# A change to a kernel

A Trainium2 kernel in Tile. Each change is traced through the code before it is run; then its result is given, and at the end why.

## The reference

~~~python
import numpy as np
def setup_inputs():
    m, k, n = 4096, 4096, 4096
    return {
        "a": np.random.randn(m, k).astype(np.float32),
        "b": np.random.randn(k, n).astype(np.float32),
        "bias": np.random.randn(n).astype(np.float32),
    }
def reference(a: np.ndarray, b: np.ndarray, bias: np.ndarray) -> np.ndarray:
    return np.tanh(np.matmul(a, b) + bias)
import numpy as _np_drawn
_drawn = setup_inputs
def setup_inputs():
    _np_drawn.random.seed(43460892)
    return _drawn()
~~~

## The kernel

This version passes the check below.

~~~python
from contextlib import ExitStack
import concourse.bass as bass
import concourse.tile as tile
from concourse import mybir
from concourse._compat import with_exitstack
from concourse.bass import ds
P = 128
QP = 32
NB = 512
NCW = 2 * NB
T = 16
TB = 4
TP = T // 2
PLAIN = 3
WARM = 8
fp32 = mybir.dt.float32
fp16 = mybir.dt.float16
bf16 = mybir.dt.bfloat16
ADD = mybir.AluOpType.add
SUB = mybir.AluOpType.subtract
MUL = mybir.AluOpType.mult
TANH = mybir.ActivationFunctionType.Tanh
COPY = mybir.ActivationFunctionType.Copy
PRODUCTS = {
    0: ("m2", "s2", "b11"),
    2: ("m5", "s5", "b22"),
    4: ("m3", "a11", "d3"),
    5: ("m1", "s1", "d1"),
    6: ("m4", "a22", "d4"),
    8: ("m6", "s6", "e6"),
    10: ("m7", "s7", "e7"),
}
SLOTS = 7
LEAD = 3
FIRST = {0: 6, 2: 0, 4: 4, 5: 5, 6: 2, 8: 8, 10: 10}
LAST = (ds(0, 384), ds(384, 128))
TWICE = {1: ("m3", "m4"), 2: ("m3", "m4"), 3: ("m3", "m4")}
TWO = {"m3": ("a11", "d3", "c", 0), "m4": ("a22", "d4", "d", 1), "m6": ("s6", "e6", "w", None)}
STREAMED = (1, 2, 3)
STREAM = ((1, 1), (0, 0), "d3", "d4", "d1", "e7", "e6")
PLACE = {
    "m3": {"s2": 0, "s5": 1, "s1": 2, "s6": 3, "s7": 0},
    "m4": {"s2": 1, "s5": 2, "s1": 0, "s6": 3, "s7": 1},
    "m6": {"s2": 0, "s5": 2, "s1": 1, "s6": 3, "s7": 2},
}
OVER = {"e6": (0, 1), "e7": (1, 0)}
HALF = (ds(0, NB // 2), ds(NB // 2, NB // 2))
QUADS = ("a11", "a12", "a21", "a22")
ORDER = "ABCCBAABCCBAABCCBAABCCBA"
ROWS = {"A": (0, 1), "B": (2, 3), "C": (4, 5)}
CTILES = (("e7_2", "e6_2"), ("e7_3", "e6_3"))
@with_exitstack
def kernel_body(
    ctx: ExitStack,
    tc: tile.TileContext,
    a: bass.AP,
    b: bass.AP,
    bias: bass.AP,
    out: bass.AP,
):
    nc = tc.nc
    M, K = a.shape
    K2, N = b.shape
    assert (M, K, K2, N) == (4096, 4096, 4096, 4096)
    NC = N // NCW
    NP = M // (2 * P)
    KQ = K // 4
    singles = ctx.enter_context(tc.tile_pool(name="singles", bufs=1))
    bops = ctx.enter_context(tc.tile_pool(name="bops", bufs=1))
    quads = ctx.enter_context(tc.tile_pool(name="quads", bufs=2))
    sums = ctx.enter_context(tc.tile_pool(name="sums", bufs=3))
    wide = ctx.enter_context(tc.tile_pool(name="wide", bufs=8))
    temps = ctx.enter_context(tc.tile_pool(name="temps", bufs=2))
    outs = ctx.enter_context(tc.tile_pool(name="outs", bufs=3))
    psum = ctx.enter_context(tc.tile_pool(name="psum", bufs=1, space=bass.MemoryType.PSUM))
    dram = ctx.enter_context(tc.tile_pool(name="dram", bufs=1, space=bass.MemoryType.DRAM))
    ctx.enter_context(tc.manual_schedule())
    def tt(out_, in0, in1, op):
        nc.vector.tensor_tensor(out=out_, in0=in0, in1=in1, op=op)
    zeros = singles.tile([P, NB], fp16, name="zeros")
    ident = singles.tile([P, P], fp16, name="ident")
    scratch = [dram.tile([P, 4, T, P], fp16, name=f"scratch_{i}") for i in range(NP)]
    def bank(n, s, what):
        two = items[n][2] is not None
        if what == "w":
            return banks[5 + 2 * (n % 2)]
        if what == "z":
            return banks[4 + 2 * (n % 2) + (s if two else 0)]
        return banks[(0 if what == "d" else 2) + (s if two else n % 2)]
    items = []
    for c in range(NC):
        order = list(range(NP)) if c % 2 == 0 else list(range(NP - 1, -1, -1))
        duo = tuple(order[:2])
        if c > 0:
            items += [(c, duo, 0, True), (c, duo, 1, True)]
        items += [(c, (i,), None, False) for i in order[2 if c else PLAIN:-2]]
        duo = tuple(reversed(order[-2:]))
        if c < NC - 1:
            items += [(c, duo, 0, False), (c, duo, 1, False)]
        else:
            items += [(c, (i,), None, False) for i in order[-2:]]
    early = {*range(5, NP)}
    partner, twos, streams = {}, {}, {}
    for c in TWICE:
        alone = [
            n for n, item in enumerate(items)
            if item[0] == c and item[2] is None and (c > 1 or item[1][0] in early)
        ]
        alone = alone[: len(alone) // 2 * 2]
        partner.update(zip(alone[::2], alone[1::2]))
        twos.update({n: [i for i in TWICE[c] if i == "m3" or n > alone[1]] for n in alone})
        if c in STREAMED:
            streams[c] = alone[2 : -2 if c == NC - 1 else None : 2]
            for n in streams[c]:
                twos[n].append("m6")
                twos[n + 1].append("m6")
    second = {v: k for k, v in partner.items()}
    def by_two(n, what):
        return what in twos.get(n, ())
    def alters(n):
        return by_two(n, "m6") and items[n + 2][2] is not None
    def again(n):
        return items[n][3]
    def stays(n):
        return n + 2 < len(items) and items[n + 2][3]
    def natural(n):
        c, pairs, part, _ = items[n]
        return not again(n) and (c == 0 or (c == 1 and pairs[0] not in early))
    def kept(n):
        c, pairs, part, _ = items[n]
        return natural(n) and (c == 1 or pairs[0] in early)
    nat, aset = {}, {}
    def load_nat(n, r):
        c, pairs, part, _ = items[n]
        for u in range(2):
            if n < LEAD:
                tl = wide.tile([P, 4, KQ // 2], fp16, name="nat", tag="wide")
                for q in (0, 2, 1, 3):
                    src = a[ds((2 * pairs[0] + r) * P, P), ds(q * KQ + u * KQ // 2, KQ // 2)]
                    nc.gpsimd.dma_start(
                        out=tl[ds(q * QP, QP), :, :],
                        in_=src.rearrange("(mb p) k -> p mb k", p=QP),
                    )
            elif part is None:
                tl = wide.tile([P, 2, KQ], fp16, name="nat", tag="wide")
                for q in (0, 2, 1, 3):
                    src = a[ds((2 * pairs[0] + r) * P + u * 2 * QP, 2 * QP), ds(q * KQ, KQ)]
                    nc.gpsimd.dma_start(
                        out=tl[ds(q * QP, QP), :, :],
                        in_=src.rearrange("(mb p) k -> p mb k", p=QP),
                    )
            else:
                tl = wide.tile([P, 4, KQ // 2], fp16, name="nat", tag="wide")
                for q in (0, 2, 1, 3):
                    src = a[ds((2 * pairs[u] + r) * P, P), ds(q * KQ + part * KQ // 2, KQ // 2)]
                    nc.gpsimd.dma_start(
                        out=tl[ds(q * QP, QP), :, :],
                        in_=src.rearrange("(mb p) k -> p mb k", p=QP),
                    )
            nat[n, r, u] = tl
    def quad(n, name):
        if name not in aset[n]:
            aset[n][name] = quads.tile([P, T, P], fp16, name=name, tag=name)
        return aset[n][name]
    def transpose(dst, src, lowest):
        nb, tb = src.shape[2], src.shape[3] // QP
        split = [(0, nb, "P mb b (t x) -> P mb b t x")]
        if lowest:
            split = [(0, 1, "P mb b (x t) -> P mb b t x"), (1, nb - 1, split[0][2])]
        for b0, n, order in split:
            if n:
                nc.vector.transpose(
                    dst[:, ds(b0 * tb, n * tb), :].rearrange(
                        "P (b t) (mb p) -> P mb b t p", t=tb, p=QP
                    ),
                    src[:, :, ds(b0, n), :].rearrange(order, t=tb),
                )
    def turn(n, name, u):
        c, pairs, part, _ = items[n]
        r, h = int(name[1]) - 1, int(name[2]) - 1
        src = nat[n, r, u].rearrange("P mb (b h k) -> P mb b h k", h=2, k=TB * QP)[:, :, :, h, :]
        if part is None and n >= LEAD:
            dst = quad(n, name)[:, :, ds(u * 2 * QP, 2 * QP)]
        else:
            dst = quad(n, name)[:, ds(u * TP, TP), :]
        transpose(dst, src, h == 0 and not part and not (u and n < LEAD))
    def stored(n, name):
        c, pairs, part, _ = items[n]
        i = QUADS.index(name)
        if part is None:
            return [(quad(n, name), scratch[pairs[0]][:, i, :, :])]
        return [
            (quad(n, name)[:, ds(s * TP, TP), :], scratch[p][:, i, ds(part * TP, TP), :])
            for s, p in enumerate(pairs)
        ]
    def keep(n, name):
        if kept(n):
            for here, there in stored(n, name):
                nc.sync.dma_start(out=there, in_=here)
    def fetch(n, name):
        for here, there in stored(n, name):
            nc.sync.dma_start(out=here, in_=there)
    def by_four(x):
        return x if len(x.shape) == 4 else x.rearrange("p (a b) m -> p a b m", b=TB)
    def asum(n, name, half=None):
        s = aset[n]
        x, y = {
            "s2": ("a21", "a22"), "s5": ("a12", "a11"), "s1": ("a22", "a11"),
            "s6": ("a21", "a11"), "s7": ("a22", "a12"),
        }[name]
        over = {"s6": "a21", "s7": "a12"}.get(name)
        if half == 1:
            pass
        elif name == "s6" and n in partner and by_two(n, "m6"):
            s[name] = side[:, :, ds(NB, NB)].rearrange("p a (b m) -> p a b m", m=P)
            tt(s[name], by_four(s[x]), by_four(s[y]), SUB)
            return
        elif over is None or stays(n):
            s[name] = sums.tile([P, T, P], fp16, name=name, tag="sum")
        else:
            s[name] = s[over]
        ts_ = ds(0, T) if half is None else ds(half * TP, TP)
        tt(s[name][:, ts_], s[x][:, ts_], s[y][:, ts_], SUB)
    bop, raw = {}, {}
    side = bops.tile([P, TB, NCW], fp16, name="side", tag="side")
    def new_bop(name, blk):
        if blk == 0 and name in ("b11", "e6"):
            bop[name, blk] = side[:, :, ds(0 if name == "b11" else NB, NB)]
        else:
            bop[name, blk] = bops.tile([P, TB, NB], fp16, name=f"{name}_{blk}", tag=f"{name}_{blk}")
        return bop[name, blk]
    def load_b(dst, c, blk, h, j, nt=TB):
        off = b.offset + (2 * blk + h) * TB * QP * N + c * NCW + j * NB
        dx, dt = (1, QP) if h or blk else (TB, 1)
        for t in range(0, TB, nt):
            for q in (0, 2, 1, 3):
                src = bass.AP(
                    tensor=b.tensor, offset=off + (q * KQ + t * dt) * N,
                    ap=[[dx * N, QP], [dt * N, nt], [1, NB]],
                )
                nc.gpsimd.dma_start(out=dst[ds(q * QP, QP), ds(t, nt)], in_=src)
    def load_raw(name, c, blk):
        raw[name, blk] = wide.tile([P, TB, NB], fp16, name=name, tag="wide")
        nt = TB // 2 if c == 2 and name == "b21" else TB
        load_b(raw[name, blk], c, blk, *((0, 1) if name == "b12" else (1, 0)), nt)
    def load_op(name, c, blk):
        load_b(new_bop(name, blk), c, blk, *((0, 0) if name == "b11" else (1, 1)))
    def bsum(name, blk):
        x, y, op = {
            "d3": ("b12", "b22", ADD), "d1": ("b11", "b22", SUB), "d4": ("b11", "b21", ADD),
            "e6": ("b11", "b12", ADD), "e7": ("b21", "b22", ADD),
        }[name]
        x, y = (bop[i, blk] if (i, blk) in bop else raw[i, blk] for i in (x, y))
        tt(new_bop(name, blk), x, y, op)
    bias_bc = singles.tile([P, NCW], fp32, name="bias_bc")
    def load_bias(c):
        nb = NB if c == NC - 1 else NCW
        for n0 in range(0, NCW, nb):
            src = bias[ds(c * NCW + n0, nb)]
            nc.sync.dma_start(
                out=bias_bc[:, ds(n0, nb)],
                in_=bass.AP(tensor=src.tensor, offset=src.offset, ap=[[0, P], *src.ap]),
            )
    def bias_parts():
        x = bops.tile([2 * QP, 2, NB], fp32, name="x", tag="d1_1")
        parts = bops.tile([2 * QP, 3, NB], bf16, name="parts", tag="d4_1")
        pick = bops.tile([2 * QP, 2, P], bf16, name="pick", tag="e6_1")
        nc.vector.memset(zeros, 0.0)
        nc.vector.memset(ident, 1.0)
        nc.vector.memset(x[:, 0], 0.0)
        nc.sync.dma_start(out=x[::QP, 0], in_=bias[:NCW].rearrange("(j n) -> j n", n=NB))
        nc.vector.memset(pick, 0.0)
        for j in range(2):
            nc.vector.memset(pick[ds(j * QP, 1), j], 1.0)
        return x, parts, pick
    def split_bias(i, x, parts, pick):
        if i == 0:
            nc.vector.tensor_scalar(
                out=parts[:, 0], in0=x[:, 0], scalar1=3e38, scalar2=-3e38,
                op0=mybir.AluOpType.min, op1=mybir.AluOpType.max,
            )
            tt(x[:, 1], x[:, 0], parts[:, 0], SUB)
        else:
            nc.vector.tensor_copy(parts[:, 1], x[:, 1])
            tt(parts[:, 2], x[:, 1], parts[:, 1], SUB)
    def spread_bias(x, parts, pick):
        ps = [psum.tile([P, NB], fp32, name="spread", tag=f"ps_{4 + j}") for j in range(2)]
        for i in range(3):
            for j in range(2):
                nc.tensor.matmul(ps[j], pick[:, j], parts[:, i], start=i == 0, stop=i == 2)
        for j in range(2):
            nc.scalar.copy(bias_bc[:, ds(j * NB, NB)], ps[j])
    state, asides = {}, {}
    def last_product(n, left, right):
        c, (pair,), part, _ = items[n]
        st = state[n, 0]
        for to, half, queue in ((st["v"], LAST[0], nc.sync), (st["w"], LAST[1], nc.scalar)):
            for t in range(T):
                nc.tensor.matmul(
                    to[:, half], aset[n][left][:, t, :], bop[right, t // TB][:, t % TB, half],
                    start=False, stop=t == T - 1, skip_group_check=True,
                )
            o = new_out()
            nc.scalar.activation(o[:, half], to[:, half], TANH)
            queue.dma_start(
                out=out[ds((2 * pair + 1) * P, P), ds(c * NCW + NB + half.start, half.size)],
                in_=o[:, half],
            )
    def product(n, what, left, right):
        c, pairs, part, _ = items[n]
        for s, pair in enumerate(pairs):
            st = state.setdefault((n, s), {})
            where = {"m2": "z", "m5": "z", "m1": "z", "m7": "z", "m3": "c", "m4": "d", "m6": "v"}[what]
            if n < LEAD:
                where = {"m1": "w", "m7": "w"}.get(what, where)
            st[where] = bank(n, s, where)
            ts_ = range(T) if part is None else range(TP)
            for i, t in enumerate(ts_):
                at = aset[n][left][:, t + s * TP, :]
                tb = t if part is None else part * TP + t
                bt = bop[right, tb // TB][:, tb % TB, :]
                nc.tensor.matmul(
                    st[where], at, bt,
                    start=(what == "m2" or n < LEAD and what == "m1") and i == 0, stop=i == len(ts_) - 1,
                    skip_group_check=True,
                )
            if n < LEAD:
                lead_after(n, what, st)
            else:
                after(n, s, what, st)
    def store(o, pair, r, c, j):
        nc.sync.dma_start(
            out=out[ds((2 * pair + r) * P, P), ds(c * NCW + j * NB, NB)], in_=o
        )
    def new_out():
        return outs.tile([P, NB], fp32, name="o", tag="o")
    def result(src, *where):
        o = new_out()
        nc.scalar.activation(o, src, TANH)
        store(o, *where)
    def after(n, s, what, st):
        c, pairs, part, _ = items[n]
        pair = pairs[s]
        first, last = part in (None, 0), part in (None, 1)
        if what == "m2":
            add21 = bias_bc[:, :NB] if first else asides[pair][0]
            add12 = bias_bc[:, NB:] if first else asides[pair][1]
            st["d"] = bank(n, s, "d")
            if by_two(n, "m4"):
                st["ds"] = temps.tile([P, NB], fp32, name="ds", tag="ds")
                tt(st["ds"], st["z"], add21, ADD)
            else:
                tt(st["d"], st["z"], add21, ADD)
            st["s"] = temps.tile([P, NB], fp32, name="s", tag="sc")
            tt(st["s"], st["z"], add12, SUB)
        elif what == "m5":
            st["c"] = bank(n, s, "c")
            if by_two(n, "m3"):
                tt(st["s"], st["z"], st["s"], SUB)
                if n in second:
                    twice_after(n, "m3")
            else:
                tt(st["c"], st["z"], st["s"], SUB)
        elif what == "m3":
            if last:
                st["cs"] = temps.tile([P, NB], fp32, name="cs", tag="sc")
                nc.scalar.copy(st["cs"], st["c"])
                if not first:
                    tt(st["cs"], st["cs"], asides[pair][2], ADD)
                result(st["c"], pair, 0, c, 1)
            else:
                asides[pair] = [
                    tl[:, i]
                    for tl in (wide.tile([P, 2, NB], fp32, name="aside", tag="wide") for _ in range(2))
                    for i in range(2)
                ]
                nc.scalar.copy(asides[pair][1], st["c"])
        elif what == "m1":
            if last:
                st["v"] = bank(n, s, "v")
                if n in partner:
                    twice(n, "m3", 2)
                if n < len(items) - 1:
                    tt(st["v"], st["cs"], st["z"], SUB)
                else:
                    st["w"] = bank(n - 1, s, "z")
                    for to, half in ((st["v"], LAST[0]), (st["w"], LAST[1])):
                        tt(to[:, half], st["cs"][:, half], st["z"][:, half], SUB)
            else:
                st["v"] = bank(n, s, "v")
                nc.scalar.activation(st["v"], st["z"], COPY, scale=-1.0)
        elif what == "m4":
            if last:
                st["ds"] = temps.tile([P, NB], fp32, name="ds", tag="ds")
                nc.scalar.copy(st["ds"], st["d"])
                if not first:
                    tt(st["ds"], st["ds"], asides[pair][3], ADD)
                result(st["d"], pair, 1, c, 0)
            else:
                nc.scalar.copy(asides[pair][0], st["d"])
        elif what == "m6":
            if last:
                result(st["v"], pair, 1, c, 1)
            else:
                nc.scalar.copy(asides[pair][2], st["v"])
        else:
            if last:
                if n in twos and n + 2 < len(items) and not again(n + 2) and not natural(n + 2):
                    fetch(n + 2, "a12")
                o = new_out()
                tt(o, st["ds"], st["z"], SUB)
                nc.scalar.activation(o, o, TANH)
                store(o, pair, 0, c, 0)
            else:
                nc.scalar.activation(asides[pair][3], st["z"], COPY, scale=-1.0)
    lefts, rights, away = [], {}, {}
    def new_right(what, *names):
        for name in names:
            rights[what, name] = wide.tile([P, TP, NB // 2], fp16, name="g", tag="wide")
    def new_lefts():
        lefts[:] = [
            tl[:, ds(i * TP, TP)]
            for tl in (wide.tile([P, T, P], fp16, name="h", tag="wide") for _ in range(2))
            for i in range(2)
        ]
    def quarter(what, r, j, i):
        return bop[TWO[what][1], 2 * r + i][:, :, HALF[j]]
    def twice_right(what, name):
        x, y, op = {
            "d1": ((0, 0), (1, 1), SUB), "d4": ((0, 0), (1, 0), ADD), "d3": ((0, 1), (1, 1), ADD),
            "e6": ((0, 0), (0, 1), ADD), "e7": ((1, 0), (1, 1), ADD),
        }[name]
        over = OVER.get(name)
        for i in range(2):
            if (what, name) in rights:
                to = rights[what, name][:, ds(i * TB, TB)]
            else:
                to = quarter(what, *over, i)
            tt(to, quarter(what, *x, i), quarter(what, *y, i), op)
    def move(what, c, out_):
        for name, (r, j) in OVER.items():
            if out_:
                away[what, c, name] = dram.tile([P, TP, NB // 2], fp16, name=f"away_{what}_{c}_{name}")
            for i in range(2):
                there = away[what, c, name][:, ds(i * TB, TB)]
                here = quarter(what, r, j, i)
                nc.sync.dma_start(*(there, here) if out_ else (here, there))
    def twice_left(n, what, name):
        left = TWO[what][0]
        p, q = (
            [by_four(aset[i][left])[:, ds(h * TP // TB, TP // TB)] for h in range(2)]
            for i in (n, partner[n])
        )
        x, y = {
            "s2": (q[0], q[1]), "s5": (p[1], p[0]), "s1": (q[1], p[0]),
            "s6": (q[0], p[0]), "s7": (p[1], q[1]),
        }[name]
        tt(by_four(lefts[PLACE[what][name]]), x, y, SUB)
    def twice_clear(n, what):
        where = TWO[what][2]
        for i, j in ((n, 1), (partner[n], 0)):
            nc.scalar.copy(bank(i, 0, where)[:, HALF[j]], zeros[:, HALF[0]])
    def twice(n, what, group):
        left_, right_, where, wh = TWO[what]
        p, q = bank(n, 0, where), bank(partner[n], 0, where)
        w = q[:, HALF[1]] if wh is None else banks[5 + 2 * (n % 2)][:, HALF[wh]]
        def one(to, left, right):
            over = OVER.get(right, right)
            for t in range(TP):
                if isinstance(left, str):
                    at = lefts[PLACE[what][left]][:, t]
                else:
                    at = by_four(aset[left[0]][left_])[:, left[1] * TP // TB + t // TB, t % TB]
                if (what, right) in rights:
                    bt = rights[what, right][:, t]
                else:
                    bt = quarter(what, *over, t // TB)[:, t % TB]
                nc.tensor.matmul(
                    to, at, bt, start=False, stop=t == TP - 1, skip_group_check=True
                )
            if what == "m6":
                pull()
        if group == 0 and what == "m6":
            one(p[:, HALF[1]], "s5", (1, 1))
            one(q[:, HALF[0]], "s2", (0, 0))
        elif group == 0:
            one(q[:, HALF[0]], "s2", (0, 0))
            one(p[:, HALF[1]], "s5", (1, 1))
        if group == 0:
            x = new_out()[:, HALF[0]]
            nc.scalar.copy(x, q[:, HALF[0]])
            tt(w, x, p[:, HALF[1]], ADD)
        elif group == 5:
            one(p[:, HALF[1]], (n, 0), "d3")
            one(q[:, HALF[0]], (partner[n], 1), "d4")
        elif group == 1:
            one(w, "s1", "d1")
            if what != "m6":
                one(q[:, HALF[0]], (partner[n], 1), "d4")
                one(p[:, HALF[1]], (n, 0), "d3")
            x = new_out()[:, HALF[0]]
            nc.scalar.copy(x, w)
            tt(p[:, HALF[0]], q[:, HALF[0]], x, SUB)
            tt(q[:, HALF[1]], p[:, HALF[1]], x, SUB)
        if group in (2, 3):
            one(p[:, HALF[0]], "s7", "e7")
        if group in (2, 4):
            one(q[:, HALF[1]], "s6", "e6")
        if group in (2, 3):
            twice_after(n, what)
        if group in (2, 4) and what != "m3":
            twice_after(partner[n], what)
    def twice_after(n, what):
        c, (pair,), part, _ = items[n]
        st = state[n, 0]
        if what == "m3":
            st["cs"] = temps.tile([P, NB], fp32, name="cs", tag="sc")
            tt(st["cs"], st["c"], st["s"], ADD)
            result(st["cs"], pair, 0, c, 1)
        elif what == "m6":
            o = new_out()
            nc.scalar.copy(o, st["v"])
            tt(o, o, bank(n, 0, "w"), ADD)
            nc.scalar.activation(o, o, TANH)
            store(o, pair, 1, c, 1)
        else:
            tt(st["ds"], st["ds"], st["d"], ADD)
            result(st["ds"], pair, 1, c, 0)
    forms, blocks, queue, pulled = {}, {}, [], [0]
    def put_form(c, name):
        forms[c, name] = dram.tile([P, TP, NB // 2], fp16, name=f"form_{c}_{STREAM.index(name)}")
        for i in range(2):
            here = ds(i * TB, TB)
            if isinstance(name, tuple):
                nc.gpsimd.dma_start(out=forms[c, name][:, here], in_=quarter("m6", *name, i))
        if not isinstance(name, tuple):
            stage = rights["m6", name] = rights["m4", ("d1", "d4", "d3")[STREAM.index(name) % 3]]
            twice_right("m6", name)
            nc.gpsimd.dma_start(out=forms[c, name], in_=stage)
            del rights["m6", name]
    def put_block(c, blk):
        blocks[c, blk] = dram.tile([P, TB, NB], fp16, name=f"block_{c}_{blk}")
        nc.gpsimd.dma_start(out=blocks[c, blk], in_=bop["e6", blk])
    def begin(c):
        queue.extend((c, name) for n in streams[c] for name in STREAM)
        for i in range(3):
            pull()
    def pull():
        if queue:
            c, name = queue.pop(0)
            pulled[0] += 1
            rights["m6", name] = bops.tile(
                [P, TP, NB // 2], fp16, name="form", tag=f"e6_{1 + pulled[0] % 3}"
            )
            nc.gpsimd.dma_start(out=rights["m6", name], in_=forms[c, name])
    def bring_block(c, blk):
        nc.gpsimd.dma_start(out=new_bop("e6", blk), in_=blocks[c, blk])
    def lead_bias(n):
        nc.scalar.copy(bank(n, 0, "d"), bias_bc[:, :NB])
    def set_aside(st):
        st["zs"] = temps.tile([P, NB], fp32, name="zs", tag="sc")
        nc.scalar.copy(st["zs"], st["z"])
    def lead_add(n):
        c, (pair,), part, _ = items[n]
        st = state[n, 0]
        if n == 0:
            set_aside(st)
        tt(st["d"], st["d"], st["zs"], ADD)
        st["ds"] = temps.tile([P, NB], fp32, name="ds", tag="ds")
        nc.scalar.copy(st["ds"], st["d"])
    def lead_after(n, what, st):
        c, (pair,), part, _ = items[n]
        if what == "m2":
            st["c"] = bank(n, 0, "c")
            tt(st["c"], bias_bc[:, NB:], st["z"], SUB)
            if n:
                set_aside(st)
        elif what == "m3":
            st["cs"] = temps.tile([P, NB], fp32, name="cs", tag="sc")
            nc.scalar.copy(st["cs"], st["c"])
            result(st["d"], pair, 1, c, 0)
        elif what == "m1":
            st["v"] = st["c"]
            tt(st["v"], st["cs"], st["w"], SUB)
        elif what == "m5":
            o = new_out()
            tt(o, st["cs"], st["z"], ADD)
            nc.scalar.activation(o, o, TANH)
            store(o, pair, 0, c, 1)
            tt(st["ds"], st["ds"], st["z"], SUB)
        elif what == "m6":
            result(st["v"], pair, 1, c, 1)
        elif what == "m7":
            o = new_out()
            tt(o, st["ds"], st["w"], SUB)
            nc.scalar.activation(o, o, TANH)
            store(o, pair, 0, c, 0)
    work = {}
    def at_slot(slot, f, *args):
        work.setdefault(slot, []).append((f, args))
    def prepare(n):
        s0 = SLOTS * (n - 1)
        part = items[n][2]
        if again(n):
            at_slot(s0, lambda: aset[n].update((i, aset[n - 2][i]) for i in QUADS))
        elif natural(n):
            loads = {0: (-5, -4), 1: (4, 5), 2: (6, 7)}.get(n, (s0 - 7, s0 - 4))
            for r in (1, 0):
                at_slot(loads[1 - r], load_nat, n, r)
                if n == 1 and r:
                    at_slot(loads[0], store_ends, "A")
            turns = {
                0: (("a22", (-2, -1)), ("a21", (-2, -1)), ("a11", (3, 3)), ("a12", (3, 4))),
                1: (("a22", (5, 6)), ("a21", (5, 6)), ("a11", (8, 9)), ("a12", (8, 9))),
                2: (("a22", (10, 10)), ("a21", (12, 12)), ("a11", (14, 14)), ("a12", (15, 15))),
                3: (("a22", (15, 15)), ("a21", (17, 17)), ("a11", (18, 18)), ("a12", (19, 19))),
            }.get(n, [(i, (s0 + x, s0 + y)) for i, (x, y) in {
                "a22": (0, 0), "a21": (2, 2), "a11": (3, 4), "a12": (5, 5)
            }.items()])
            for name, at in turns:
                at_slot(at[0], turn, n, name, 0)
            for name, at in turns:
                at_slot(at[1], turn, n, name, 1)
                if n == 0 and name == "a22":
                    at_slot(-1, asum, n, "s2", 0)
                if n:
                    at_slot(at[1], keep, n, name)
        else:
            behind = n - 2 in partner
            for name, at in (
                ("a22", 1 if behind and by_two(n - 2, "m4") else 0), ("a21", 1),
                ("a11", -1 if n in second else 0 if behind else 2), ("a12", 4),
            ):
                if name != "a12" or n - 2 not in twos:
                    at_slot(s0 + at, fetch, n, name)
        late = stays(n)
        end_ = n == len(items) - 1
        sums_at = {"s2": 4, "s5": 6, "s1": 9}
        sums_at["s6"] = 12 if late else 13 if end_ else 8
        sums_at["s7"] = 15 if late else 12 if end_ else 13
        if n == 0:
            at_slot(-1, asum, n, "s2", 1)
            sums_at = {"s1": 10, "s5": 11, "s6": 12, "s7": 13}
        elif n == 1:
            sums_at = {"s2": 6, "s1": 9, "s5": 9, "s6": 13, "s7": 15}
        elif n == 2:
            sums_at = {"s2": 6, "s1": 8, "s5": 9, "s6": 12, "s7": 13}
        elif n == 3:
            sums_at["s2"] = 3
        elif n - 2 in partner and by_two(n - 2, "m4"):
            sums_at["s2"] = 3
        if n - 2 in twos and n not in twos and part is None:
            sums_at["s5"] = 8
        if n in second and alters(second[n]):
            sums_at["s7"] = 11
        if by_two(n, "m6"):
            sums_at["s6"] = 10 if n in partner else 5
        for name, at in sums_at.items():
            at_slot(s0 + at, asum, n, name)
        if n < LEAD:
            at_slot(s0 + 11, lead_add, n)
            if n:
                at_slot(s0 + 4, lead_bias, n)
    def change(c, part, n):
        s0 = SLOTS * n
        blks = (2 * part, 2 * part + 1)
        for i, blk in enumerate(blks):
            at_slot(s0 + 1, load_op, "b11", c, blk)
            at_slot(s0 + 3, load_op, "b22", c, blk)
            at_slot(s0 + (4 if part else -3), load_raw, "b12", c, blk)
            at_slot(s0 + (8 if part else -2), load_raw, "b21", c, blk)
            s1 = s0 + 2 * part + i
            at_slot(s1 + 8, bsum, "d3", blk)
            at_slot(s1 + 9, bsum, "e6", blk)
            at_slot(s1 + 11, bsum, "d1", blk)
            at_slot(s1 + 12, bsum, "d4", blk)
            at_slot(s1 + 13, bsum, "e7", blk)
    mb = {}
    def opening_b(i, *js):
        for j in js or (0, 1):
            name = f"b{i % 2 + 1}{j + 1}"
            if i % 2 == j:
                load_op(name, 0, i // 2)
            else:
                load_raw(name, 0, i // 2)
    def right(kt, j):
        i, t = divmod(kt, TB)
        name = f"b{i % 2 + 1}{j + 1}"
        return (bop if i % 2 == j else raw)[name, i // 2][:, t, :]
    def down(m, j, k0, k1, fresh=False, stop=False):
        for kt in range(k0, k1):
            nc.tensor.matmul(
                mb[m % 4, j], aq[m, kt // T][:, kt % T, :], right(kt, j),
                start=fresh and kt == k0, stop=stop and kt == k1 - 1, skip_group_check=True,
            )
    aq = {}
    for h in range(2):
        for m in range(4):
            aq[m, h] = quads.tile([P, T, P], fp16, name=f"o{QUADS[m]}", tag=QUADS[m])
        for m in ROWS["C"]:
            aq[m, h] = bops.tile([P, T, P], fp16, name="ao", tag=CTILES[h][m - 4])
    rest = [(temps, "sc"), (temps, "ds"), (outs, "o"), (temps, "sc"), (temps, "ds"), (outs, "o"), (outs, "o")]
    taken = [0]
    def narrow(name):
        pool, tag = rest[taken[0] % len(rest)]
        taken[0] += 1
        return pool.tile([P, NB], fp32, name=name, tag=tag)
    spill = {}
    def put_aside(m, j):
        spill[m, j] = narrow("spill")
        nc.scalar.copy(spill[m, j], mb[m % 4, j])
    def bring_back(m, j):
        nc.scalar.copy(mb[m % 4, j], spill.pop((m, j)))
    def add_bias(m, aside):
        for j in range(2):
            to = spill[m, j] if aside else mb[m, j]
            tt(to, to, bias_bc[:, ds(j * NB, NB)], ADD)
    landed = {}
    def land(key, m, k0, nk, nrow=2):
        tl = sums.tile([P, 4 * nrow, nk * QP], fp16, name="land", tag="sum")
        for q in (0, 2, 1, 3):
            src = a[ds(m * P, nrow * P), ds(q * KQ + k0 * QP, nk * QP)]
            nc.gpsimd.dma_start(
                out=tl[ds(q * QP, QP)], in_=src.rearrange("(mb p) k -> p mb k", p=QP)
            )
        landed[key] = (tl, m, k0, nk)
    def turn_in(key, rows, k0=None, nk=None):
        tl, m0, l0, ln = landed[key]
        k0, nk = (l0, ln) if k0 is None else (k0, nk)
        for m in rows:
            src = tl[:, ds(4 * (m - m0), 4), ds((k0 - l0) * QP, nk * QP)]
            transpose(
                aq[m, k0 // T][:, ds(k0 % T, nk), :],
                src.rearrange("P mb (b k) -> P mb b k", k=min(nk, TB) * QP), k0 == 0,
            )
    def fill(n, w):
        ps = psum.tile([P, NB], fp32, name="warm", tag="ps_3")
        for i in range(n):
            nc.tensor.matmul(
                ps[:, ds(0, w)], zeros[:, :P], zeros[:, :w], start=i == 0, stop=i == n - 1
            )
    first = sums.tile([P, 4, 4, TB * QP], fp16, name="first", tag="sum")
    coarse = [bops.tile([P, 4, TB * QP], fp32, name="coarse", tag=t) for t in ("d3_1", "d3_2")]
    def load_first(m, queue, out_):
        src = a[ds(m * P, P), :].rearrange("p (q k) -> p q k", q=4)[:, :, ds(0, TB * QP)]
        queue.dma_start(out=out_, in_=src)
    load_first(0, nc.sync, coarse[0])
    load_first(1, nc.scalar, coarse[1])
    bias_tiles = bias_parts()
    fill(WARM, NB)
    load_first(2, nc.gpsimd, first[:, 2])
    nc.gpsimd.affine_select(
        out=ident, in_=ident, compare_op=mybir.AluOpType.is_equal, fill=0.0,
        base=0, pattern=[[-1, P]], channel_multiplier=1,
    )
    load_first(3, nc.gpsimd, first[:, 3])
    new_bop("b11", 0)
    raw["b12", 0] = side[:, :, ds(NB, NB)]
    for t in range(0, TB, 2):
        for q in (0, 2, 1, 3):
            src = bass.AP(
                tensor=b.tensor, offset=b.offset + (q * KQ + t) * N,
                ap=[[TB * N, QP], [N, 2], [1, NCW]],
            )
            nc.gpsimd.dma_start(out=side[ds(q * QP, QP), ds(t, 2), :], in_=src)
    land("C0", 4, 0, TP)
    opening_b(1)
    land("B1", 2, TB, TP)
    def turn_first(m, copy):
        if m < 2:
            copy(first[:, m], coarse[m])
        if m == 0:
            split_bias(0, *bias_tiles)
        tp = psum.tile([P, TB, P], fp16, name="tp", tag=f"ps_{4 + m}")
        for t in range(TB):
            nc.tensor.transpose(tp[:, t, :], first[:, m, :].rearrange("P q (x t) -> P t (q x)", t=TB)[:, t], ident)
        for t in range(0, TB, 2):
            copy(aq[m, 0][:, ds(t, 2), :], tp[:, ds(t, 2), :])
    turn_first(0, nc.vector.tensor_copy)
    fill(1, NB)
    turn_first(1, nc.scalar.copy)
    fill(3, NB)
    split_bias(1, *bias_tiles)
    turn_first(2, nc.vector.tensor_copy)
    fill(1, NB)
    turn_first(3, nc.scalar.copy)
    spread_bias(*bias_tiles)
    fill(2, NB)
    land("A1", 0, TB, TP)
    opening_b(2)
    for m in range(4):
        for j in range(2):
            mb[m, j] = psum.tile([P, NB], fp32, name=f"ps_{2 * m + j}", tag=f"ps_{2 * m + j}")
    banks = [mb[i] for i in ((3, 0), (0, 0), (2, 1), (1, 0), (2, 0), (0, 1), (3, 1), (1, 1))]
    ends = {}
    def end(m, j):
        if m in ROWS["C"]:
            if m not in ends:
                ends[m] = wide.tile([P, 2, NB], fp32, name="ends", tag="wide")
            o = ends[m][:, j]
        else:
            ends[m, j] = o = narrow("o") if m in ROWS["B"] or (m, j) == (0, 1) else new_out()
        nc.scalar.activation(o, mb[m % 4, j], TANH)
    def store_ends(g):
        for j in range(2):
            for m in reversed(ROWS[g]):
                nc.gpsimd.dma_start(
                    out=out[ds(m * P, P), ds(j * NB, NB)],
                    in_=ends[m][:, j] if g == "C" else ends[m, j],
                )
    def visit(v):
        g = ORDER[v]
        i = ORDER[:v].count(g)
        rows = ROWS[g]
        across = [(m, j) for j in range(2) for m in rows]
        if v == 0:
            for m in range(4):
                for j in range(2):
                    down(m, j, 0, 2, True)
        if i == 0 and g in "AB":
            for m, j in across:
                down(m, j, 2, TB, stop=True)
                if g == "A":
                    put_aside(m, j)
            return
        leaves = g != "B" and g != ORDER[v + 1]
        if i == 7:
            across = [(m, j) for j in range(2) for m in reversed(rows)]
        for m, j in across if v > 4 else [(m, j) for m in rows for j in range(2)]:
            down(m, j, TB * i, TB * (i + 1), i == 0, leaves or i == 7)
            if i == 7:
                end(m, j)
                if (m, j) == (3, 0):
                    lead_bias(0)
                if g == "B":
                    bring_back(*next(iter(spill)))
            elif leaves:
                put_aside(m, j)
            other = m + 4 if g == "A" else m - 4
            if leaves and i < 7 and (other, j) in spill:
                bring_back(other, j)
    def last_visit(j):
        for m in ROWS["A"]:
            down(m, j, 7 * TB, 8 * TB, stop=True)
            end(m, j)
    for slot, f, *args in (
        (-22, turn_in, "C0", (4, 5)),
        (-21, add_bias, 2, False), (-21, add_bias, 3, False),
        (-20, add_bias, 0, True), (-20, add_bias, 1, True),
        (-20, land, "C2", 4, TP, TP), (-20, opening_b, 3),
        (-19, turn_in, "B1", (2,), TB, 2), (-19, turn_in, "B1", (2,), TB + 2, 2),
        (-19, turn_in, "B1", (3,), TB, TB),
        (-18, turn_in, "A1", (0,), TB, 2), (-18, turn_in, "A1", (0,), TB + 2, 2),
        (-18, turn_in, "A1", (1,), TB, TB), (-18, turn_in, "A1", (0, 1), TP, TB),
        (-17, turn_in, "B1", (2, 3), TP, TB),
        (-17, land, "B3", 2, 3 * TB, TP), (-17, land, "A3", 0, 3 * TB, TP), (-17, opening_b, 4),
        (-17, add_bias, 4, True), (-17, add_bias, 5, True), (-17, bsum, "d4", 0),
        (-16, turn_in, "C2", (4, 5)),
        (-15, land, "C4", 4, T, TP), (-15, opening_b, 5),
        (-15, bsum, "d3", 0), (-15, bsum, "e6", 0), (-14, bsum, "d1", 0), (-14, bsum, "e7", 0),
        (-13, turn_in, "B3", (2, 3), 3 * TB, TB), (-13, turn_in, "B3", (2, 3), T, TB),
        (-13, turn_in, "A3", (0, 1), 3 * TB, TB), (-13, turn_in, "A3", (0, 1), T, TB),
        (-12, land, "B5", 2, 5 * TB, TP), (-12, land, "A5", 0, 5 * TB, TP), (-12, opening_b, 6),
        (-12, bsum, "d4", 1), (-12, bsum, "d3", 1), (-11, bsum, "e6", 1), (-11, bsum, "d1", 1),
        (-10, turn_in, "C4", (4, 5)), (-10, bsum, "e7", 1),
        (-9, land, "C6", 4, 6 * TB, TP), (-9, opening_b, 7),
        (-9, bsum, "d4", 2), (-8, bsum, "d3", 2), (-8, bsum, "e6", 2),
        (-7, turn_in, "B5", (2, 3)), (-7, turn_in, "A5", (0, 1)),
        (-6, land, "AB7", 0, 7 * TB, TB, 4),
        (-6, bsum, "d1", 2), (-6, bsum, "e7", 2),
        (-4, turn_in, "C6", (4, 5)),
        (-3, bsum, "d4", 3), (-3, bsum, "d3", 3), (-3, bsum, "d1", 3),
        (-2, turn_in, "AB7", (2, 3)),
        (0, turn_in, "AB7", (0, 1)), (0, bsum, "e6", 3), (1, bsum, "e7", 3),
        (0, store_ends, "B"), (7, store_ends, "C"),
    ):
        at_slot(slot, f, *args)
    for n in range(len(items)):
        aset[n] = {}
        prepare(n)
    for c in range(1, NC):
        n = next(n for n in range(len(items)) if items[n][0] == c)
        change(c, 0, n - 2)
        change(c, 1, n - 1)
        at_slot(SLOTS * (n - 1) + 3, load_bias, c)
    for c in TWICE:
        s0 = SLOTS * next(n for n in range(len(items)) if items[n][0] == c)
        at_slot(s0 + 10, rights.clear)
        at_slot(s0 + 10, new_right, "m3", "d1", "d4", "d3")
        for i, name in enumerate(("d1", "d4", "d3", "e6", "e7")):
            at_slot(s0 + 10 + i, twice_right, "m3", name)
        at_slot(s0 + 10, new_right, "m4", "d1")
        at_slot(s0 + 14, new_right, "m4", "d4", "d3")
        later = 0
        if c in STREAMED:
            later = 8
            for at, name in zip((15, 15, 15, 16, 17, 19, 20), STREAM):
                at_slot(s0 + at, put_form, c, name)
            for blk in range(4):
                at_slot(s0 + 21, put_block, c, blk)
                at_slot(SLOTS * streams[c][-1] + 15, bring_block, c, blk)
            at_slot(s0 + 30, begin, c)
        for at, name in ((15 + later, "d1"), (16 + later, "d4"), (17 + later, "d3"), (28, "e6"), (29, "e7")):
            at_slot(s0 + at, twice_right, "m4", name)
        at_slot(s0 + 14, new_lefts)
        if c < NC - 1:
            s1 = SLOTS * max(n for n in partner if items[n][0] == c)
            for what, there, back in (("m3", 6, 13 if c == 1 else 6), ("m4", 10, 14)):
                at_slot(s0 + there, move, what, c, True)
                at_slot(s1 + back, move, what, c, False)
    groups = {}
    for n in partner:
        s0 = SLOTS * n
        for name, at in (("s2", 1), ("s5", 1), ("s1", 2), ("s6", 3), ("s7", 4)):
            at_slot(s0 + at, twice_left, n, "m3", name)
        at_slot(s0 + 2, twice_clear, n, "m3")
        groups.setdefault(s0 + 2, []).append((n, "m3", 0))
        groups.setdefault(s0 + 4, []).append((n, "m3", 1))
        if by_two(n, "m6"):
            for name, at in (("s5", 7), ("s2", 8), ("s1", 10), ("s6", 10), ("s7", 10)):
                at_slot(s0 + at, twice_left, n, "m6", name)
            at_slot(s0 + 8, twice_clear, n, "m6")
            groups[s0 + 9] = [(n, "m6", 0)]
            groups[s0 + 10] = [(n, "m6", 5)]
            groups[s0 + 12] = [(n, "m6", 1)]
            groups[s0 + (13 if alters(n) else 14)] = [(n, "m6", 2)]
        if by_two(n, "m4"):
            for name, at in (("s2", 4), ("s5", 5), ("s1", 6), ("s6", 6), ("s7", 7)):
                at_slot(s0 + at, twice_left, n, "m4", name)
            at_slot(s0 + 5, twice_clear, n, "m4")
            groups[s0 + 6] = [(n, "m4", 0)]
            groups[s0 + 7] = [(n, "m4", 1)]
            if partner[n] == len(items) - 1:
                groups[s0 + 8] = [(n, "m4", 3)]
                groups[s0 + 13] = [(n, "m4", 4)]
            else:
                at = 9 if by_two(n, "m6") else 8
                groups.setdefault(s0 + at, []).append((n, "m4", 2))
    for slot in range(1 - len(ORDER), SLOTS * len(items) + 4):
        for f, args in work.get(slot, ()):
            f(*args)
        if slot < 0:
            visit(slot + len(ORDER) - 1)
        elif slot == 3:
            last_visit(0)
            last_visit(1)
        for pos, p in PRODUCTS.items():
            n, r = divmod(slot - pos, SLOTS)
            if p[0] == "m7" and alters(second.get((slot - 6) // SLOTS)):
                n, r = divmod(slot - 6, SLOTS)
            elif p[0] == "m7" and r == 0 and alters(second.get(n)):
                continue
            if r == 0 and 0 <= n < len(items):
                if n < LEAD:
                    product(n, *PRODUCTS[FIRST[pos]])
                elif p[0] in ("m3", "m4", "m6") and by_two(n, p[0]):
                    pass
                elif n < len(items) - 1 or p[0] not in ("m6", "m7"):
                    product(n, *p)
                elif p[0] == "m6":
                    product(n, *PRODUCTS[10])
                else:
                    last_product(n, *PRODUCTS[8][1:])
        for group in groups.get(slot, ()):
            twice(*group)
_INS = ['a', 'b', 'bias']
_OUTS = [((4096, 4096), 'float32')]
def kernel(**inputs):
    import numpy as _np
    import concourse.bacc as _bacc
    import concourse.tile as _tile
    from concourse import mybir as _mybir
    from concourse.bass_utils import run_bass_kernel_spmd as _run
    nc = _bacc.Bacc("TRN2", target_bir_lowering=False, num_devices=1)
    arrays, args = {}, []
    for name in _INS:
        a = _np.ascontiguousarray(inputs[name])
        if a.dtype.kind in "iu":
            a = a.astype(_np.int64)
        arrays[f"in_{name}_dram"] = a
        args.append(nc.dram_tensor(f"in_{name}_dram", a.shape, _mybir.dt.from_np(a.dtype), kind="ExternalInput").ap())
    for i, (shape, dtype) in enumerate(_OUTS):
        dt = _mybir.dt.from_np(_np.dtype(dtype))
        args.append(nc.dram_tensor(f"out_{i}_dram", shape, dt, kind="ExternalOutput").ap())
    with _tile.TileContext(nc) as tc:
        kernel_body(tc, *args)
    r = _run(nc, [arrays], core_ids=[0])
    got = tuple(r.results[0][f"out_{i}_dram"] for i in range(len(_OUTS)))
    return got[0]
~~~

## The check

Each version is built for the chip and then run in the instruction-level simulator with its race detector on. The run must end, and the outputs must be finite and agree with the reference within bounds. A version can fail by a data race, a semaphore race, a deadlock, NaN or inf, wrong values, a read of memory that it has not written, or a refusal by the build. The simulator fills memory that was never written with NaN and refuses most reads of bytes that still belong to an earlier tile. Tile gives a tile its slot at its first write; tiles of one tag take their slots in the order in which the code first writes them, while other ready work may be reordered; a deadlock over slots is found when the kernel is built.

## Change 1, to the kernel above

~~~diff
--- before.py
+++ after.py
@@ -68,7 +68,8 @@
     singles = ctx.enter_context(tc.tile_pool(name="singles", bufs=1))
     bops = ctx.enter_context(tc.tile_pool(name="bops", bufs=1))
     quads = ctx.enter_context(tc.tile_pool(name="quads", bufs=2))
-    sums = ctx.enter_context(tc.tile_pool(name="sums", bufs=3))
+    sums = ctx.enter_context(tc.tile_pool(name="sums", bufs=2))
+    spare = ctx.enter_context(tc.tile_pool(name="spare", bufs=1))
     wide = ctx.enter_context(tc.tile_pool(name="wide", bufs=8))
     temps = ctx.enter_context(tc.tile_pool(name="temps", bufs=2))
     outs = ctx.enter_context(tc.tile_pool(name="outs", bufs=3))
@@ -110,15 +111,13 @@
         partner.update(zip(alone[::2], alone[1::2]))
         twos.update({n: [i for i in TWICE[c] if i == "m3" or n > alone[1]] for n in alone})
         if c in STREAMED:
-            streams[c] = alone[2 : -2 if c == NC - 1 else None : 2]
+            streams[c] = alone[2:-2:2]
             for n in streams[c]:
                 twos[n].append("m6")
                 twos[n + 1].append("m6")
     second = {v: k for k, v in partner.items()}
     def by_two(n, what):
         return what in twos.get(n, ())
-    def alters(n):
-        return by_two(n, "m6") and items[n + 2][2] is not None
     def again(n):
         return items[n][3]
     def stays(n):
@@ -200,6 +199,13 @@
     def fetch(n, name):
         for here, there in stored(n, name):
             nc.sync.dma_start(out=here, in_=there)
+    turns = [0]
+    def new_sum(shape, dt, name, n=None):
+        pool = sums
+        if n is None or not (by_two(n, "m6") or by_two(n - 2, "m6")):
+            turns[0] += 1
+            pool = spare if turns[0] % 3 == 0 else sums
+        return pool.tile(shape, dt, name=name, tag="sum")
     def by_four(x):
         return x if len(x.shape) == 4 else x.rearrange("p (a b) m -> p a b m", b=TB)
     def asum(n, name, half=None):
@@ -216,7 +222,7 @@
             tt(s[name], by_four(s[x]), by_four(s[y]), SUB)
             return
         elif over is None or stays(n):
-            s[name] = sums.tile([P, T, P], fp16, name=name, tag="sum")
+            s[name] = new_sum([P, T, P], fp16, name, n)
         else:
             s[name] = s[over]
         ts_ = ds(0, T) if half is None else ds(half * TP, TP)
@@ -506,9 +512,16 @@
             one(p[:, HALF[0]], "s7", "e7")
         if group in (2, 4):
             one(q[:, HALF[1]], "s6", "e6")
-        if group in (2, 3):
+        if group in (2, 3) and what != "m6":
             twice_after(n, what)
-        if group in (2, 4) and what != "m3":
+        if group in (2, 4) and what == "m4":
+            twice_after(partner[n], what)
+        if group == 6:
+            for i in (n, partner[n]):
+                state[i, 0]["o"] = new_out()
+                nc.scalar.copy(state[i, 0]["o"], state[i, 0]["v"])
+        if group == 7:
+            twice_after(n, what)
             twice_after(partner[n], what)
     def twice_after(n, what):
         c, (pair,), part, _ = items[n]
@@ -518,8 +531,7 @@
             tt(st["cs"], st["c"], st["s"], ADD)
             result(st["cs"], pair, 0, c, 1)
         elif what == "m6":
-            o = new_out()
-            nc.scalar.copy(o, st["v"])
+            o = st["o"]
             tt(o, o, bank(n, 0, "w"), ADD)
             nc.scalar.activation(o, o, TANH)
             store(o, pair, 1, c, 1)
@@ -543,15 +555,15 @@
         nc.gpsimd.dma_start(out=blocks[c, blk], in_=bop["e6", blk])
     def begin(c):
         queue.extend((c, name) for n in streams[c] for name in STREAM)
-        for i in range(3):
+        for i in range(4):
             pull()
     def pull():
         if queue:
             c, name = queue.pop(0)
             pulled[0] += 1
-            rights["m6", name] = bops.tile(
-                [P, TP, NB // 2], fp16, name="form", tag=f"e6_{1 + pulled[0] % 3}"
-            )
+            i = pulled[0] % 4
+            pool, tag = (bops, f"e6_{i}") if i else (spare, "sum")
+            rights["m6", name] = pool.tile([P, TP, NB // 2], fp16, name="form", tag=tag)
             nc.gpsimd.dma_start(out=rights["m6", name], in_=forms[c, name])
     def bring_block(c, blk):
         nc.gpsimd.dma_start(out=new_bop("e6", blk), in_=blocks[c, blk])
@@ -651,8 +663,6 @@
             sums_at["s2"] = 3
         if n - 2 in twos and n not in twos and part is None:
             sums_at["s5"] = 8
-        if n in second and alters(second[n]):
-            sums_at["s7"] = 11
         if by_two(n, "m6"):
             sums_at["s6"] = 10 if n in partner else 5
         for name, at in sums_at.items():
@@ -717,7 +727,7 @@
             tt(to, to, bias_bc[:, ds(j * NB, NB)], ADD)
     landed = {}
     def land(key, m, k0, nk, nrow=2):
-        tl = sums.tile([P, 4 * nrow, nk * QP], fp16, name="land", tag="sum")
+        tl = new_sum([P, 4 * nrow, nk * QP], fp16, "land")
         for q in (0, 2, 1, 3):
             src = a[ds(m * P, nrow * P), ds(q * KQ + k0 * QP, nk * QP)]
             nc.gpsimd.dma_start(
@@ -739,7 +749,7 @@
             nc.tensor.matmul(
                 ps[:, ds(0, w)], zeros[:, :P], zeros[:, :w], start=i == 0, stop=i == n - 1
             )
-    first = sums.tile([P, 4, 4, TB * QP], fp16, name="first", tag="sum")
+    first = new_sum([P, 4, 4, TB * QP], fp16, "first")
     coarse = [bops.tile([P, 4, TB * QP], fp32, name="coarse", tag=t) for t in ("d3_1", "d3_2")]
     def load_first(m, queue, out_):
         src = a[ds(m * P, P), :].rearrange("p (q k) -> p q k", q=4)[:, :, ds(0, TB * QP)]
@@ -923,7 +933,8 @@
             groups[s0 + 9] = [(n, "m6", 0)]
             groups[s0 + 10] = [(n, "m6", 5)]
             groups[s0 + 12] = [(n, "m6", 1)]
-            groups[s0 + (13 if alters(n) else 14)] = [(n, "m6", 2)]
+            groups[s0 + 14] = [(n, "m6", 6), (n, "m6", 2)]
+            groups[s0 + 15] = [(n, "m6", 7)]
         if by_two(n, "m4"):
             for name, at in (("s2", 4), ("s5", 5), ("s1", 6), ("s6", 6), ("s7", 7)):
                 at_slot(s0 + at, twice_left, n, "m4", name)
@@ -946,10 +957,6 @@
             last_visit(1)
         for pos, p in PRODUCTS.items():
             n, r = divmod(slot - pos, SLOTS)
-            if p[0] == "m7" and alters(second.get((slot - 6) // SLOTS)):
-                n, r = divmod(slot - 6, SLOTS)
-            elif p[0] == "m7" and r == 0 and alters(second.get(n)):
-                continue
             if r == 0 and 0 <= n < len(items):
                 if n < LEAD:
                     product(n, *PRODUCTS[FIRST[pos]])
~~~

### Trace

1. The hunks in order.
- `sums` goes from 3 buffers to 2, and a one-buffer pool `spare` is added.
- `streams[c]` becomes `alone[2:-2:2]` for every c; `alters` goes.
- `new_sum` sends every third call to `spare`, except for items with `by_two(n, "m6")` or `by_two(n - 2, "m6")`.
- `asum`, `land` and `first` use it.
- `twice` gains groups 6 and 7: v is copied to `state[..]["o"]` early, and `twice_after` for m6 uses that copy.
- `begin` pulls four forms; `pull` rotates e6_1, e6_2, e6_3 and spare "sum".
- The `alters` cases for s7, the m6 group slot and the m7 position go.

2. Space. All "sum" tiles are 4096 bytes per partition: [16,128] fp16, `land` [8,256] or [16,128], `first` [4,4,128], and `form` [8,256]. Three buffers become 2+1, so the total is unchanged. `turns` is also assigned inside `prepare`, but there it is that function's own local, so `new_sum` still sees the list.

3. Items. c=0 gives n=0..12 (11 and 12 are duos). c=1 gives duos 13, 14, singles 15..26 and duos 27, 28. c=2 gives duos 29, 30, singles 31..42 and duos 43, 44. c=3 gives duos 45, 46 and singles 47..60. `alone` is 15..22, 31..42 and 47..60. Streams were 17,19,21 / 33..41 / 49..57; they are now 17,19 / 33,35,37,39 / 49..57. So `items[n + 2]` of a streamed n is always a paired single, and every `alters` would be false. Its removal loses nothing.

4. Can the fixed third turn block on `spare` early on? The turns are first 1, C0 2, B1 3 (spare), A1 4, C2 5, B3 6 (spare), A3 7, C4 8, B5 9 (spare), A5 10, C6 11, AB7 12 (spare). B1's last `turn_in` at -17 is listed before `land` of B3; B3 ends at -13 before B5 at -12; B5 ends at -7 before AB7 at -6. AB7 ends at slot 0; the next spare tile is s5 of item 0 (turn 15) at slot 4. A1 takes a `sums` slot after every `turn_first` has read `first`. No wait points forward.

5. Ordinary items: s2 is written at 7n-3 and read at 7n, s5 at 7n-1 and 7n+2, s1 at 7n+2 and 7n+5. Items that `stays` add s6 (7n+5 to 7n+8) and s7 (7n+8 to 7n+10). For 11..14 the spare turns are 48 s1 (79-82), 51 s5 (83-86), 54 s2 (88-91), 57 s7 (92-94), 60 s5 (97-100): disjoint. From turn 48 to turn 60 the other two slots carry 49 (81-84), 50 (82-85), 52 (85-87), 53 (86-89), 55 (89-92), 56 (90-93), 58 (93-96), 59 (95-98), never three at once. For 27..30 spare holds 81 (188-191), 84 (194-197), 87 (198-201), 90 (202-205), 93 (207-210). For 43..46 it holds 102 (297-301), 105 (305-308), 108 (309-311), 111 (313-316), 114 (317-320), 117 (324-327). Their `sums` entries never exceed two either.

6. Do streamed items fit in two `sums` slots? Item 17: s2 116-119, s5 118-121, s1 121-124. Item 18: 123-126, 125-128, 128-131. Item 19 has s2 one slot early: 129-133, 132-135, 135-138. At the work of 135, s5(19) is alive but s2(19) was read at 133. Items 20 to 22 repeat this. Item 23 returns to turns: s2 157 in sums, s5 162 in spare. It holds.

7. Does a sum take `spare` while a form is live? For c=1, `begin` is at 91+30=121; the last spare sum before it is s5(16), read at 114. Items 17..22 use `sums`; the last form is consumed at 7·19+14=147, before 162. For c=2, `begin` is at 233 against s2(32) read at 224, and the end at 287 against s2(43) at 297. For c=3, `begin` is at 345 against s1(48) read at 341; items 49..60 all use `sums`. There is no overlap.

8. Form rotation. One pair runs seven `one` calls in the order (1,1), (0,0), d3, d4, d1, e7, e6, which is STREAM, and each pulls once. Call k frees form k, and the pull brings form k+4 into the same buffer. The names repeat every 7, so a prefetch of 4 never overwrites a key that is still needed. `pulled` goes 1..14, 15..42, 43..77; four consecutive values always give four different buffers. The old e6 tiles in e6_1..3 are last read by m6(16) at 120, m6(32) at 232 and m6(48) at 344, each one slot before `begin`, and `put_block` saved them.

9. Items 21, 22, 41, 42 now use plain m6. Who writes e6 for them? `bring_block` at 7·19+15=148 (288 for c=2) covers all four blocks; m6(21) is at 155 and m6(41) at 295. Block 0 is in `side`: its borrower s6(19) is last read in group 5 at 143. s6(21) no longer lives in `side`; it overwrites a21 at 148, after s2(21) at 143. Their m4 group 2 comes at s0+8: partner `ds` was written by m2 at s0+7, and s6, s7 lefts at s0+6 and s0+7. The state is present.

10. A suspicious fetch: a21(43) is emitted at slot 295, ahead of m6(41) in that slot, which still reads the old tile. The DMA waits for the release, but m6(41) needs e6 and s6, written at 288, and v, written at 292. The DVE reads the new a21 at 297. The wait resolves without a cycle.

11. Duos 43 and 44 after the removed m7 shift. m2(43) at 301 starts banks[6] and banks[7]; m4's use of banks[7] as w ended at 294, and m7(41) used banks[6] at 297. m7(42) uses banks[4] at 304; m2(44) starts it at 308. v(42) in banks[2] finishes at 302, before m5(43) at 303. `fetch(44, "a12")` follows m7(42) at 304, and s5(44) reads it at 307.

12. Groups 6 and 7. At s0+14 both v values exist (m1 at s0+5 and s0+12), and both are copied to `o`. The c banks are cleared only at s0+16. Group 2 then finishes p and q; group 7 at s0+15 reads both w banks, and n+2's m3 rewrites w at s0+16. Two of three `o` buffers are held, with no `new_out` between the groups. `groups[s0 + 14]` and `[s0 + 15]` collide with no key of the next pair (s0+16 onward). The next lefts are written at s0+15, after group 2.

13. Legality: the copy goes from PSUM to SBUF on ScalarE; the add has one PSUM input, as the Trainium skill's PSUM page requires of VectorE; the form DMAs are DRAM to SBUF.

14. Weighing: no fault was met. The riskiest access is the form in `spare`, closed by `if n is None or not (by_two(n, "m6") or by_two(n - 2, "m6"))`. The forecast is a pass, with small remaining doubt about slot order in the build.

Verdict before the run: it passes the check (chance of passing: 88 in 100).

### Result

The version passed the check. It also gave the right result on a Trainium2 chip.

## Why change 1 passed

A near version deadlocked:

~~~text
DeadlockException: Deadlock detected!
Tile s2_8990 (needed by I-8991, InstTensorTensor from kernel.py::80) is waiting for a slot of tag 'sum' of pool 'spare' (bufs=1); all of that tag's slots are held by form_8951.
If the tiles on a line above must be live at the same time, raise bufs= for their tag or give some of them another tag.
  line 992, in kernel: with _tile.TileContext(nc) as tc:
~~~

From that version to this one:

~~~diff
--- before.py
+++ after.py
@@ -203,5 +203,5 @@
     def new_sum(shape, dt, name, n=None):
         pool = sums
-        if not by_two(n, "m6"):
+        if n is None or not (by_two(n, "m6") or by_two(n - 2, "m6")):
             turns[0] += 1
             pool = spare if turns[0] % 3 == 0 else sums
~~~

The easiest place to break is `spare`, whose single "sum" slot serves both sums and every fourth form (`(bops, f"e6_{i}") if i else (spare, "sum")`). Sums must stay out of it while forms stream. `by_two(n, "m6")` keeps items 33 to 40 out. It misses 41 and 42, which `alone[2:-2:2]` excludes from streaming. The first sums of item 41, s2 at slot 283 and s5 at 286, are made while pair 39 still uses forms; those of item 42 begin at 291, after the last form read at 287. `by_two(n - 2, "m6")` covers those.

The near version lacked that clause, and its exemption also left items 21 and 22 counting turns. By count, s2 of item 41 is then turn 108, a multiple of 3, and goes to `spare` at slot 283. Form pull 40 ("d1" of pair 39) takes the slot at 282 and is last read at 285. That matmul needs `lefts` "s1", which the vector engine writes at 283 behind the s2 subtraction. So s2 waits for the form, and the form's reader waits for work behind s2. The message names s2_8990 and form_8951, not the item, so the pair is likely this one. Item 21 escapes: its s2 is turn 68.

With the clause, items 41 and 42 use `sums`, and the next spare sum is s2 of item 43 at 297. The slot rule comes from the code and the message.

The trace in hindsight. Step 7 decided it, helped by step 6: the streamed items and the two after them fit in two `sums` slots, and `spare` holds only forms from each `begin` to the last form read (121 to 147, 233 to 287, 345 onward). Step 14 named the very line that the near version lacked. Step 5's turn numbers recount correctly. Step 5's general slots do not describe items 0 to 2, whose sums sit at other slots; the run closes that gap. The result settles step 14's doubt about slot order in the build. No step rested on left-out lines.

To carry over. When two kinds of tile share a one-buffer tag, list the slots in which each is live and check that the guard also covers items prepared early, just after the guarded range ends. Recount any rotating counter, since the exemption itself shifts which tile lands there.
